# A change to a kernel

A Trainium2 kernel in raw Bass. Each change is traced through the code before it is run; then its result is given, and at the end why.

## The inputs

From the reference program:

~~~python
D_MODEL = 1024
BATCH = 1
SEQ = 128
DEPTH = 1
DEC_BATCH = 1
DEC_SEQ = 512
PAST_LEN = 128
F32 = jnp.float32
GRID_W = 64
D_MIX = 512
A_HEADS = 8
A_HD = 64
A_LORA_W = 64
A_LORA_A = 64
A_LORA_G = 128
B_HEADS = 8
B_HD = 64
WIN_R = 8
WIN_C = 16
C_GROUP = 16
C_GROUPS = D_MIX // C_GROUP
C_STATE = 64
N_EXPERTS = 64
TOP_K = 8
N_GROUPS = 8
TOPK_GROUPS = 4
D_EXPERT = 128
D_SHARED = 128
ROUTED_SCALE = 2.5
LN_EPS = 1e-5
GN_EPS = 64e-5
NEG = -1e30
Q_BLOCK = 128
DN_ALPHA = (2 * DEPTH) ** 0.25
DN_BETA = (8 * DEPTH) ** -0.25
A_COLS = 3 * D_MIX + 2 * A_LORA_W + 2 * A_LORA_A + A_LORA_G
IN_COLS = A_COLS + 3 * D_MIX + D_MIX + 3 * D_MODEL
kernel_name = 'hybrid_rwkv7_natten_s5_moe_diffusion_step'
~~~

The reference program's inputs, by name, type and shape:

~~~text
x_prompt: float32 [1, 128, 1024]
x_sample: float32 [1, 512, 1024]
c: float32 [1, 1024]
cache_na_k: float32 [1, 1, 8, 128, 64]
cache_na_v: float32 [1, 1, 8, 128, 64]
state_rwkv: float32 [1, 1, 2, 8, 64, 64]
state_s5_re: float32 [1, 1, 2, 32, 64]
state_s5_im: float32 [1, 1, 2, 32, 64]
c_ctx: float32 [1024]
w_ada: float32 [1, 1024, 6144]
b_ada: float32 [1, 6144]
w_in: float32 [1, 1024, 7040]
rwkv_mu: float32 [1, 1920]
rwkv_w0: float32 [1, 2, 512]
rwkv_w2: float32 [1, 2, 64, 512]
rwkv_a0: float32 [1, 2, 512]
rwkv_a2: float32 [1, 2, 64, 512]
rwkv_g2: float32 [1, 128, 512]
rwkv_kk: float32 [1, 512]
rwkv_ka: float32 [1, 512]
rwkv_rk: float32 [1, 512]
rwkv_gn_g: float32 [1, 512]
rwkv_gn_b: float32 [1, 512]
na_rpb: float32 [1, 8, 15, 31]
s5_a_re: float32 [1, 2, 32, 64]
s5_a_im: float32 [1, 2, 32, 64]
s5_log_dt: float32 [1, 2, 32]
s5_b_re: float32 [1, 32, 64, 16]
s5_b_im: float32 [1, 32, 64, 16]
s5_c_re: float32 [1, 32, 16, 64]
s5_c_im: float32 [1, 32, 16, 64]
s5_d: float32 [1, 512]
s5_w_glu: float32 [1, 512, 512]
s5_b_glu: float32 [1, 512]
w_branch: float32 [1, 3, 512, 1024]
w_out: float32 [1, 1024, 1024]
ln1_g: float32 [1, 1024]
ln1_b: float32 [1, 1024]
router_w: float32 [1, 1024, 64]
router_bias: float32 [1, 64]
exp_w_gate: float32 [1, 64, 1024, 128]
exp_w_up: float32 [1, 64, 1024, 128]
exp_w_down: float32 [1, 64, 128, 1024]
sh_w_gate: float32 [1, 1024, 128]
sh_w_up: float32 [1, 1024, 128]
sh_w_down: float32 [1, 128, 1024]
ln2_g: float32 [1, 1024]
ln2_b: float32 [1, 1024]
~~~

## The kernel

This version passes the check below. Parts that the changes do not touch are left out, as marked.

~~~python
import itertools
from contextlib import ExitStack
import concourse.bass as bass
from concourse import mybir
from concourse.alu_op_type import AluOpType as ALU
F32 = mybir.dt.float32
F32R = mybir.dt.float32r
I32 = mybir.dt.int32
U32 = mybir.dt.uint32
ACT = mybir.ActivationFunctionType
AX = mybir.AxisListType
ds = bass.ds
P = 128
D = 1024
# ... lines 15 to 19 left out
MT = MIX // P
HEADS, HD = 8, 64
# ... lines 22 to 24 left out
GRID_W, WIN_C, WIN_R = 64, 16, 8
# ... lines 26 to 92 left out
def s5_cmul(eng, link, out_re, out_im, xr, xi, yr, yi, t, negate_im=False):
# ... lines 94 to 106 left out
def front_phase(nc, m, a):
    with ExitStack() as ctx:
        def sb(name, shape, dt=F32):
            return ctx.enter_context(nc.sbuf_tensor(name, shape, dt))
        def pb(name, shape):
            return ctx.enter_context(nc.psum_tensor(name, shape, F32))
# ... lines 113 to 128 left out
        def s5b(name, shape):
            return s5c.enter_context(nc.sbuf_tensor(name, shape, F32))
# ... lines 131 to 139 left out
        rows = s5b("s5_rows", [P, P])
# ... lines 141 to 211 left out
        with nc.Block() as block:
# ... lines 213 to 377 left out
            def _(pe):
                mm, turn = nc.tensor.matmul, nc.tensor.transpose
# ... lines 380 to 662 left out
            def _(dve):
# ... lines 664 to 696 left out
                def power(lo, n, by):
                    for i in range(n):
                        fr, fi, xr, xi = pw[:, 0, by - 1], pw[:, 1, by - 1], pw[:, 0, i], pw[:, 1, i]
# ... lines 700 to 773 left out
                def masked(d, j4):
                    i = 4 * d + j4
                    mk = msk[:, d].rearrange("p t h -> p (t h)").unsqueeze(1).to_broadcast([P, 4, P])
# ... lines 777 to 781 left out
                    for e in range(2):
                        o = tt[:, 8 * j4 + e:8 * j4 + 8:2, :]
                        x = px[e][:].rearrange("p (j q) -> p j q", j=4)
                        if d == 0:
                            V.tensor_tensor(o, x, mk, ALU.mult).then_inc(m.s_t_sb, 1)
# ... lines 787 to 870 left out
                V.tensor_tensor(cm[:].rearrange("p (j c) -> p j c", c=2), ps_ad[:, 32:96].rearrange("p (j c) -> p j c", c=2),
                                m.pcol[:, b0 + 16:b0 + 48].unsqueeze(2).to_broadcast([P, ADA_LATE, 2]), ALU.add).then_inc(m.s_cm, 1)
# ... lines 873 to 875 left out
def s5_scan(nc, m, a):
    NSL = 2 * NC
    with ExitStack() as ctx:
        def sb(name, shape):
            return ctx.enter_context(nc.sbuf_tensor(name, shape, F32))
# ... lines 881 to 890 left out
        def pb(name, shape):
            return ctx.enter_context(nc.psum_tensor(name, shape, F32))
# ... lines 893 to 907 left out
        with nc.Block() as block:
# ... lines 909 to 967 left out
            def _(act):
                for n in range(8):
                    act.wait_ge(m.s_ut_mm, n + 1)
                    by_group = ut[0:NC, n // 2].rearrange("c (g s h) -> c s g h", g=8, s=CH)[:, 4 * (n % 2):4 * (n % 2) + 4]
                    nc.scalar.activation(by_group, ps_u[0:NC, n % 2].rearrange("c s (g h) -> c s g h", g=8),
                                         ACT.Identity).then_inc(m.s_ut_sb, 1)
                for n in range(8):
                    act.wait_ge(m.s_u_mm, n + 1)
                    nc.scalar.activation(u_sb[:, 4 * n:4 * n + 4, :], ps_u[:, n % 2, :, 0:NC], ACT.Identity).then_inc(m.s_u_sb, 1)
                for n in range(16):
                    c, d, j4 = n // 8, n // 4 % 2, n % 4
                    act.wait_ge(m.s_zz_mm, n + 1)
                    nc.scalar.activation(zz[:, c, 4 * j4:4 * j4 + 4, d * NC:(d + 1) * NC], ps_z[:, n % 4, :, 0:NC],
                                         ACT.Identity).then_inc(m.s_zz_sb, 1)
# ... lines 982 to 1020 left out
        with nc.Block() as block:
# ... lines 1022 to 1109 left out
            def _(act):
                def evict(j4):
                    act.wait_ge(m.s_y5_mm, 2 * j4 + 2)
                    nc.scalar.activation(by_token(j4, 1), y_out(j4, 1), ACT.Identity).then_inc(m.s_wt_sb, 1)
# ... lines 1114 to 1138 left out
def rwkv_phase(nc, m, a):
    with ExitStack() as ctx:
        def sb(name, shape):
            return ctx.enter_context(nc.sbuf_tensor(name, shape, F32))
# ... lines 1143 to 1207 left out
def attention_lane(nc, m, a, ctx):
# ... lines 1209 to 1211 left out
    def sb(name, shape):
        return ctx.enter_context(nc.sbuf_tensor(name, shape, F32))
# ... lines 1214 to 1243 left out
    def sp_lane(sp):
# ... lines 1245 to 1267 left out
        for i in range(NT + 1):
            yield
            if i:
                sp.wait_ge(m.n_yz, i)
                t = slice((i - 1) * P, i * P)
# ... lines 1273 to 1275 left out
    def pool_lane(pool):
# ... lines 1277 to 1280 left out
        for h in heads():
            for o in range(HSLOTS):
                if h + 1 < HEADS and o == 6:
                    pool.wait_ge(m.n_rev, 16 * (h + 2))
                    lo = rev[:, :, WIN_C:GRID_W]
                    nc.gpsimd.affine_select(out=lo, in_=lo, compare_op=ALU.is_ge, fill=NEG, base=WIN_C // 2 + GRID_W - WIN_C - 1,
# ... lines 1287 to 1292 left out
    def pe_lane(pe):
# ... lines 1294 to 1303 left out
        for h in range(HEADS):
            q, hr = h // 2, slice((h % 2) * HD, (h % 2 + 1) * HD)
            b, hc = q % 2, slice((h % 2) * HD, (h % 2 + 1) * HD)
# ... lines 1307 to 1345 left out
        V = nc.vector
# ... lines 1347 to 1388 left out
    def act_lane(act):
        A = nc.scalar.activation
        for o in range(HSLOTS):
            yield
        def out(h, i):
# ... lines 1394 to 1396 left out
            A(y_tok[:, i, h * HD:(h + 1) * HD], ps_y[:, P:P + HD], ACT.Identity, scale=rinv[:]).then_inc(m.n_o, 1)
        for h in range(HEADS):
            for i in range(NT):
# ... lines 1400 to 1404 left out
                sl = slice(0, TS + P) if i < QT else slice(TS, TS + P)
                A(p_sb[:, sl], s_sb[:, sl], ACT.Exp, bias=nmax[:], accum_out=rsum[:]).then_inc(m.n_ex, 1)
                yield
                if i < QT:
# ... lines 1409 to 1411 left out
                    A(pT[:, 0:TS], ps_x[:], ACT.Identity).then_inc(m.n_pA, 1)
# ... lines 1413 to 1415 left out
    return sp_lane, pool_lane, pe_lane, dve_lane, act_lane
def rwkv_units(nc, m, a):
# ... lines 1418 to 1423 stand in the diff
        sig, kd, bd, r_in, kk = (sb(x, [P, MT, P]) for x in ("ru_sig", "ru_kd", "ru_bd", "ru_r", "ru_kk"))
        rh, ah = (sb(x, [P, 2, MT, P]) for x in ("rc_r", "rc_a"))
        kh, bh, rkd = (sb(x, [P, MT, P]) for x in ("rc_k", "rc_b", "rc_rkd"))
        cs, dm, dp = (sb(x, [P, MT, P]) for x in ("rc_cs", "rc_dm", "rc_dp"))
        ex = sb("rc_ex", [P, 3, MT, P])
# ... lines 1429 to 1437 stand in the diff
        ys, yq = sb("rc_ys", [P, HEADS, HD]), sb("rc_yq", [P, HEADS, HD])
        mv = sb("rc_mv", [P, 4, HEADS])
        banks = ctx.enter_context(nc.psum_tensor("ps_c", [P, 4, MT, P], F32))
# ... lines 1441 to 1451 stand in the diff
        g_sp, g_pe, g_act = gate_lane(nc, m, a, ctx)
        t_sp, t_pool, t_pe, t_dve, t_act = attention_lane(nc, m, a, ctx)
        def chunk(n):
            i, d = n // 2, n % 2
# ... lines 1456 to 1464 stand in the diff
            @block.sync
            def _(sp):
                fill = Lane(t_sp(sp), g_sp(sp))
                def load(n):
                    t = slice(chunk(n) * P, (chunk(n) + 1) * P)
                    if n:
                        sp.wait_ge(m.c_d, n)
                        sp.wait_ge(m.c_stage, n)
                    for buf, u in ((sig, U_SIG + n % 2), (r_in, U_R), (kk, U_KK), (kd, U_KD + n % 2), (bd, U_BD + n % 2)):
                        sp.dma_start(buf[:], m.u_dram[u, :, :, t]).then_inc(m.c_sg if buf is sig else m.c_in, 16)
# ... lines 1475 to 1478 left out
                sp.dma_start(m.vt[:], m.vtok_dram.rearrange("t p c -> p t c")).then_inc(m.c_vt, 16)
                sp.dma_start(m.lg[:], m.lg_dram).then_inc(m.c_vt, 16)
# ... lines 1481 to 1491 left out
            def _(pe):
                mm = nc.tensor.matmul
                fill = Lane(t_pe(pe), g_pe(pe))
                fill(FILL_START)
                for n in range(UNITS):
# ... lines 1497 to 1523 stand in the diff
                        last.then_inc(m.c_kb_mm, 1)
                    fill(FILL_TURNED[1])
                    pe.wait_ge(m.c_kb, n * 2 + 1)
# ... lines 1527 to 1555 stand in the diff
                            for q in range(MT):
                                for e in range(2):
                                    last = mm(bank[2 + e][:, q, 0:HD], akt[:, e, q, :], vh(n, 2 * q + e), start=False, stop=(q == MT - 1))
                                    if q == MT - 1:
                                        last.then_inc(m.c_rh_mm, 1)
# ... lines 1561 to 1587 stand in the diff
                        for e in range(2):
                            mm(bank[2 + e][:, q, 0:HD], r_[half[e], q, :], sts[half[e], q, :], start=(q == 0), stop=False)
                    for q in range(MT):
# ... lines 1591 to 1603 stand in the diff
                            h = 2 * q + e
                            mm(s_ps[half[e], q, 0:HD], ktok[:, h * HD:(h + 1) * HD], vh(n, h), start=(q == 0), stop=False)
                    fill(FILL_STATE)
                    pe.wait_ge(m.c_un, n + 1)
                    for e in range(2):
                        for q in range(MT):
                            last = mm(bank[2 + e][:, q, 0:HD], rbt[:, e, q, :], un[:, e, q, :], start=False, stop=(q == MT - 1))
                        last.then_inc(m.c_y_mm, 1)
                    for q in range(MT):
                        for e in range(2):
                            h = 2 * q + e
                            last = mm(s_ps[half[e], q, 0:HD], btok[:, h * HD:(h + 1) * HD], un[:, e, q, :], start=False,
# ... lines 1616 to 1620 left out
            def _(dve):
                V = nc.vector
                fill = Lane(t_dve(dve), iter(()))
                def scans(n):
                    dve.wait_ge(m.c_sg, 16 * (n + 1))
                    if n:
                        dve.wait_ge(m.c_ex, n)
                    for q in range(MT):
                        last = V.tensor_tensor_scan(cs[:, q, :], ones[:], sig[:, q, :], 0.0, ALU.mult, ALU.add)
                    last.then_inc(m.c_cs, 1)
                    dve.wait_ge(m.c_cs, n * 2 + 1)
                    V.tensor_tensor(dm[:], cs[:], cs[:, :, P // 2 - 1:P // 2].to_broadcast([P, MT, P]), ALU.subtract).then_inc(m.c_cs, 1)
                    dve.wait_ge(m.c_cs, n * 2 + 2)
                    V.tensor_tensor(dp[:], dm[:], sig[:], ALU.subtract).then_inc(m.c_d, 1)
                def sums(n):
                    dve.wait_ge(m.c_y, n * 2 + 2)
# ... lines 1637 to 1639 left out
                def squares(n):
                    dve.wait_ge(m.c_sq, n + 1)
                    V.tensor_reduce(mv[:, 2], yq[:], AX.X, ALU.add).then_inc(m.c_sqs, 1)
# ... lines 1643 to 1651 stand in the diff
                fill(FILL_START)
                for n in range(UNITS):
                    d = n % 2
                    if n // 2 == STEPS:
                        V.memset(m.st[:, d], 0.0).then_inc(m.c_stz, 1)
                        dve.wait_ge(m.c_stz, d + 1)
# ... lines 1658 to 1675 stand in the diff
                                    bank[2][:, 0:1, 0:HEADS], ALU.add).then_inc(m.c_bo, 1)
                    if n:
                        squares(n - 1)
# ... lines 1679 to 1699 stand in the diff
                            if n:
                                dve.wait_ge(m.c_s_mm, n)
                            if n >= 2:
                                dve.wait_ge(m.c_st, n - 1)
                            dve.wait_ge(m.c_ex, n + 1)
                            V.tensor_tensor(sts[:], m.st[:, d], fs[:, d, 0].unsqueeze(2).to_broadcast([P, MT, HD]),
                                            ALU.mult).then_inc(m.c_sts, 1)
                        if j < LJ - 1:
# ... lines 1708 to 1710 left out
                    V.tensor_tensor(m.st[:, d], sts[:], s_ps[:, :, 0:HD], ALU.add).then_inc(m.c_s, 1)
                    dve.wait_ge(m.c_s, n + 1)
                    V.tensor_tensor(m.st[:, d], m.st[:, d], fs[:, d, 1].unsqueeze(2).to_broadcast([P, MT, HD]),
# ... lines 1714 to 1719 left out
            def _(act):
                A = nc.scalar.activation
                fill = Lane(t_act(act), g_act(act))
                def exps(n, k):
                    d, c = n % 2, DECAY_C
                    if k == 0:
                        act.wait_ge(m.c_d, n + 1)
                        if n:
                            act.wait_ge(m.c_stage, n)
# ... lines 1729 to 1734 left out
                    A(fs[:, d, d], cs[:, :, P // 2 - 1], ACT.Exp, scale=-c)
                    A(fs[:, d, 1 - d], dm[:, :, P - 1], ACT.Exp, scale=-c).then_inc(m.c_ex, 1)
                def squares(n):
                    act.wait_ge(m.c_yc, n + 1)
                    A(yq[:], ys[:], ACT.Square).then_inc(m.c_sq, 1)
                for k in range(3):
                    exps(0, k)
# ... lines 1742 to 1751 stand in the diff
                    fill(FILL_LAST + FILL_TURNED[0])
                    for b, out in ((2, ktok), (3, btok)):
                        act.wait_ge(m.c_kb_mm, n * 2 + b - 1)
# ... lines 1755 to 1765 stand in the diff
                                A(rhs[:, e], bank[2 + e][:, :, 0:HD], ACT.Identity).then_inc(m.c_rh, 1)
                            fill(FILL_RHS)
# ... lines 1768 to 1771 left out
                        if j < LJ - 1:
# ... lines 1773 to 1775 left out
                    A(un[:], u_ps, ACT.Identity, scale=-1.0).then_inc(m.c_un, 1)
# ... lines 1777 to 1779 left out
                    for e in range(2):
                        act.wait_ge(m.c_y_mm, n * 2 + e + 1)
                        A(ys[:, e:HEADS:2, :], bank[2 + e][:, :, 0:HD], ACT.Identity).then_inc(m.c_y, 1)
# ... lines 1783 to 1786 left out
            def _(pool):
                G = nc.gpsimd
                fill = Lane(t_pool(pool), iter(()))
                def hats(n):
                    d = n % 2
                    pool.wait_ge(m.c_ex, n + 1)
                    pool.wait_ge(m.c_in, 64 * (n + 1))
# ... lines 1794 to 1798 left out
                    G.tensor_tensor(bh[:], bd[:], ex[:, 1], ALU.mult).then_inc(m.c_ab, 1)
                    G.tensor_tensor(kh[:], kd[:], ex[:, 1], ALU.mult)
                    G.tensor_tensor(rh[:, d], r_in[:], ex[:, 0], ALU.mult)
                    G.tensor_tensor(rkd[:], r_in[:], kd[:], ALU.mult).then_inc(m.c_stage, 1)
                def centre(n):
                    pool.wait_ge(m.c_mu, n + 1)
                    G.tensor_tensor(ys[:], ys[:], mv[:, 1].unsqueeze(2).to_broadcast([P, HEADS, HD]), ALU.subtract).then_inc(m.c_yc, 1)
                def scaled(n):
# ... lines 1807 to 1809 left out
                    G.tensor_tensor(ys[:], ys[:], mv[:, 3].unsqueeze(2).to_broadcast([P, HEADS, HD]), ALU.mult).then_inc(m.c_nrm, 1)
# ... lines 1811 to 1817 left out
                for n in range(UNITS):
                    d = n % 2
                    if n:
# ... lines 1821 to 1838 stand in the diff
                            fill(FILL_MID)
                        if j == 4 and n + 1 < UNITS:
                            hats(n + 1)
                        if j < LJ - 1:
# ... lines 1843 to 1847 left out
def rwkv_finish(nc, m, a):
    with ExitStack() as ctx:
        def sb(name, shape):
            return ctx.enter_context(nc.sbuf_tensor(name, shape, F32))
# ... lines 1852 to 1861 left out
        with nc.Block() as block:
# ... lines 1863 to 1888 left out
            def _(pool):
                for t in range(NT):
                    nc.gpsimd.tensor_tensor(bv[:, t], m.vt[:, t].rearrange("p (h v) -> p h v", h=HEADS),
                                            m.bon[:, t].unsqueeze(2).to_broadcast([P, HEADS, HD]), ALU.mult).then_inc(m.f_bv, 1)
# ... lines 1893 to 1906 left out
            def _(act):
                for d in range(2):
                    act.wait_ge(m.f_s_mm, d + 1)
                    nc.scalar.activation(so[:, d].rearrange("v h k -> v (h k)"), ps_s[0:HD, d, :], ACT.Identity).then_inc(m.f_s, 1)
                for t in range(NT):
                    act.wait_ge(m.f_t_mm, t + 1)
                    nc.scalar.activation(ya[:, :, t * P:(t + 1) * P], ps_t[:, t % 2, :].rearrange("p (q c) -> p q c", q=MT),
                                         ACT.Identity).then_inc(m.f_t, 1)
# ... lines 1915 to 1918 left out
def merge_phase(nc, m, a):
# ... lines 1920 to 1924 left out
    with ExitStack() as c2:
        def sb2(name, shape, dt=F32):
            return c2.enter_context(nc.sbuf_tensor(name, shape, dt))
# ... lines 1928 to 1943 left out
        with nc.Block() as block:
            @block.sync
            def _(sp):
                for t, (n, f) in enumerate(ORDER):
# ... lines 1948 to 1963 left out
            def _(pool):
                G = nc.gpsimd
                for t in range(LAST):
# ... lines 1967 to 1969 left out
                    G.tensor_tensor(w_lo[:, t % 2], w[:, t % 4], w_hi[:, t % 2].bitcast(F32), ALU.subtract).then_inc(m.g_wlo, 1)
            @block.tensor
            def _(pe):
                for t in range(LAST):
# ... lines 1974 to 1979 left out
                    for o, sl in ((pb_0[:, b, 0:NH], slice(0, NH)), (pb_1[:, b, 0:NH], slice(NH, N))):
# ... lines 1981 to 1987 left out
            def _(act):
                A = nc.scalar.activation
                def rounded(t):
# ... lines 1991 to 1993 left out
                    A(w_hi[:, t % 2], w[:, t % 4], ACT.Identity).then_inc(m.g_whi, 1)
                def branch(b):
# ... lines 1996 to 1998 left out
                    A(y_hi[:, b % 2], y_in[:, b % 2], ACT.Identity).then_inc(m.g_yhi, 1)
                rounded(0)
                for k in range(MT):
                    act.wait_ge(y_quarter[k], 16)
                    A(y_hi[:, 0, k], y_in[:, 0, k], ACT.Identity).then_inc(m.g_yhi, 1)
# ... lines 2004 to 2015 left out
            def _(dve):
                V = nc.vector
                def branch(b):
                    dve.wait_ge(m.g_yhi, MT + b)
                    V.tensor_tensor(y_lo[:, b % 2], y_in[:, b % 2], y_hi[:, b % 2].bitcast(F32), ALU.subtract).then_inc(m.g_ylo, 1)
                for k in range(MT):
                    dve.wait_ge(m.g_yhi, k + 1)
                    V.tensor_tensor(y_lo[:, 0, k], y_in[:, 0, k], y_hi[:, 0, k].bitcast(F32), ALU.subtract).then_inc(m.g_ylo, 1)
                for t, (n, f) in enumerate(ORDER):
# ... lines 2025 to 2049 left out
def residual_router_phase(nc, m, a):
# ... lines 2051 to 2054 left out
    with ExitStack() as ctx:
        def sb(name, shape, dt=F32):
            return ctx.enter_context(nc.sbuf_tensor(name, shape, dt))
# ... lines 2058 to 2069 left out
        before, ones = sb("ro_before", [P, P]), sb("ro_ones", [P, P])
# ... lines 2071 to 2082 left out
        ps_c = ctx.enter_context(nc.psum_tensor("ps_rc", [P, NT + 1, E_N], F32))
        ps_j, ps_je = ps_t[:, 0, :], ps_t[:, 1, :]
        pg = {(0, 0): ps_o[:, 1, 0:TS], (1, 0): ps_o[:, 1, TS:2 * TS], (0, 1): ps_o[:, 0, 0:TP], (1, 1): ps_o[:, 0, TS:TS + TP]}
        halves = (slice(0, TS), slice(TS, N))
# ... lines 2087 to 2092 left out
        with nc.Block() as block:
# ... lines 2094 to 2108 left out
            def _(pool):
# ... lines 2110 to 2131 left out
                for c, sl in enumerate(halves):
# ... lines 2133 to 2140 left out
            def _(pe):
                mm = nc.tensor.matmul
                def project(t):
                    if t >= 2:
                        pe.wait_ge(m.o_tp, t - 1)
                    for h in range(2):
                        for k in range(FT):
                            last = mm(ps_o[:, t % 2, ts512(h)], mT[:, k, t * P:(t + 1) * P], wo[:, k, ts512(h)],
# ... lines 2149 to 2159 left out
                def logits(t):
# ... lines 2161 to 2165 left out
                    for k in range(KT):
                        last = mm(ps[:, t, :], m.h2T[:, k, t * P:(t + 1) * P], rw[:, k, :], start=(k == 0), stop=(k == KT - 1))
# ... lines 2168 to 2230 left out
            def _(act):
# ... lines 2232 to 2235 left out
                def turned(t):
                    for h in range(2):
                        act.wait_ge(m.o_t_mm, 2 * t + h + 1)
                        A(m.h2T[:, 4 * h:4 * h + 4, t * P:(t + 1) * P], ps_t[:, h].rearrange("p (k c) -> p k c", k=4),
                          ACT.Identity).then_inc(m.o_ht, 1)
# ... lines 2241 to 2252 left out
                for c, sl in enumerate(halves):
                    act.wait_ge(m.u_up, c + 1)
                    A(sg[:, sl], pg[0, c], ACT.Silu).then_inc(m.u_sg, 1)
                    A(hu[:, sl], pg[1, c], ACT.Identity).then_inc(m.u_hu, 1)
                for t in range(NT):
                    for n in (2 * t, 2 * t + 1):
                        act.wait_ge(m.u_dn, n + 1)
                        A(m.acc[:, n // 2, ts512(n % 2)], ps_o[:, (n // 2 + 1) % 2, ts512(n % 2)], ACT.Identity).then_inc(m.u_acc, 1)
            @block.vector
            def _(dve):
# ... lines 2263 to 2267 left out
                def residual(t):
# ... lines 2269 to 2274 left out
                    V.tensor_scalar(x, x, mv[:, t, 0:1], mv[:, t, 3:4], ALU.subtract, ALU.mult).then_inc(m.o_nrm, 1)
# ... lines 2276 to 2372 left out
def moe_phase(nc, m, a):
    with ExitStack() as ctx:
        def sb(name, shape, dt=F32):
            return ctx.enter_context(nc.sbuf_tensor(name, shape, dt))
# ... lines 2377 to 2402 left out
        with nc.Block() as block:
# ... lines 2404 to 2451 left out
            def _(pe):
                mm = nc.tensor.matmul
# ... lines 2454 to 2487 left out
            def _(act):
                def turned(s, n):
                    act.wait_ge(m.j_turn, n + 1)
                    wait(act, m.j_up, n - 1)
                    nc.scalar.activation(xT[:, s], ps_x[:, s].rearrange("p (k c) -> p k c", k=KT), ACT.Identity).then_inc(m.j_xt, 1)
# ... lines 2493 to 2509 left out
            def _(dve):
# ... lines 2511 to 2515 left out
                def rows(i, s):
# ... lines 2517 to 2538 left out
def combine_phase(nc, m, a):
    with ExitStack() as ctx:
        def sb(name, shape, dt=F32):
            return ctx.enter_context(nc.sbuf_tensor(name, shape, dt))
        NR, HALF, BYPE = 8, TOPK // 2, 6
        own = sb("cb_rows", [P, NR - 3, HALF, D])
        diag = sb("cb_diag", [P, 3, BYPE, P])
        rows = [own[:, r] for r in range(NR - 3)] + [m.xg[:]]
# ... lines 2547 to 2560 left out
        with nc.Block() as block:
            @block.sync
            def _(sp):
                y_tok = m.yj_dram.rearrange("(t p j) d -> t p j d", p=P, j=TOPK)
                for q in range(2 * NT):
# ... lines 2566 to 2571 left out
                    if q == 0:
                        sp.dma_start(rows[0][:, 0:HALF // 2], y_tok[0, :, 0:HALF // 2, :]).then_inc(m.e_first, 16)
# ... lines 2574 to 2645 left out
def build(nc, a):
# ... lines 2647 to 2661 left out
    with ExitStack() as ctx:
        m.phase_sems = []
        def sb(stack, name, shape):
            return stack.enter_context(nc.sbuf_tensor(name, shape, F32))
# ... lines 2666 to 2672 left out
            m.lev = sb(mixer, "lev", [P, 2, LEVELS, P])
# ... lines 2674 to 2743 left out
~~~

## The check

Each version is built for the chip and then run in the instruction-level simulator with its race detector on. The run must end, and the outputs must be finite and agree with the reference within bounds. A version can fail by a data race, a semaphore race, a deadlock, NaN or inf, wrong values, a read of memory that it has not written, or a refusal by the build. The simulator fills memory that was never written with NaN and refuses most reads of bytes that still belong to an earlier tile. The race detector takes semaphore waits and drains, with what follows from them, as order. Queue order serves between TensorE's matmuls and transposes, except in the row-tile case below; on another engine it does not order a compute instruction's write after an earlier compute instruction's read, whatever the distance. It also counts as data races, when nothing orders them, two engines on one PSUM bank and 32-partition quadrant, reads included; two matmuls from different row tiles of one tiling mode into one bank and quadrant; and two Pool instructions in which different Q7 cores both read or both write the same 16 partitions, the cores being counted from each operand's start partition. A wait on an engine's compute instruction covers its earlier compute instructions. Most reads of SBUF or PSUM bytes last written under another tensor's name are refused, padding included.

## Change 1, to the kernel above

~~~diff
--- before.py
+++ after.py
@@ -1418,6 +1418,7 @@
     STEPS = TS // P
     UNITS = 2 * (STEPS + 1)
     LJ = LEVELS - 1
+    SB = HD // 2
     with ExitStack() as ctx:
         def sb(name, shape):
             return ctx.enter_context(nc.sbuf_tensor(name, shape, F32))
@@ -1429,9 +1430,11 @@
         fs = sb("rc_fs", [P, 2, 2, MT])
         ones = sb("rc_ones", [P, P])
         akt, rkt, rbt = (sb(x, [P, 2, MT, P]) for x in ("rc_akt", "rc_rkt", "rc_rbt"))
-        lo, lc, xi, yi, yx, gg, lj = (sb(x, [P, 2, MT, HD]) for x in
-                                      ("rc_l", "rc_lc", "rc_x", "rc_y", "rc_yx", "rc_g", "rc_lj"))
-        levc, idc = sb("rc_lev", [P, 2, LJ, HD]), sb("rc_id", [P, HD])
+        lo, lc, gg, x64, yc64 = (sb(x, [P, 2, MT, HD]) for x in ("rc_l", "rc_lc", "rc_g", "rc_xh", "rc_yh"))
+        xi, yi = sb("rc_x", [P, 2, MT, SB]), sb("rc_y", [P, 2, MT, SB])
+        g32, lj = gg[:, :, :, 0:SB], gg[:, :, :, SB:HD]
+        yx = sb("rc_yx", [P, 2, 2, MT, HD])
+        levc, idc = sb("rc_lev", [P, 2, LJ - 1, SB]), sb("rc_id", [P, SB])
         ktok, btok = sb("rc_ktok", [P, MIX]), sb("rc_btok", [P, MIX])
         sts = sb("rc_sts", [P, MT, HD])
         rhs, un = sb("rc_rhs", [P, 2, MT, HD]), sb("rc_un", [P, 2, MT, HD])
@@ -1441,11 +1444,11 @@
         bank = [banks[:, i] for i in range(4)]
         u_ps = bank[0].rearrange("p q c -> p (q c)").rearrange("p (e q v) -> p e q v", e=2, q=MT)
         s_ps = bank[1]
-        (m.c_vt, m.c_sg, m.c_ab, m.c_in, m.c_one, m.c_cs, m.c_d, m.c_ex, m.c_stage, m.c_gr, m.c_L, m.c_gd, m.c_y1, m.c_xd, m.c_x1, m.c_lj, m.c_g,
+        (m.c_vt, m.c_sg, m.c_ab, m.c_in, m.c_one, m.c_cs, m.c_d, m.c_ex, m.c_stage, m.c_gr, m.c_L, m.c_gd, m.c_y1, m.c_xd, m.c_x1, m.c_exp, m.c_lj, m.c_g,
          m.c_gsb, m.c_yg, m.c_xg, m.c_yup, m.c_xup, m.c_kb_mm, m.c_kb, m.c_bo_mm, m.c_bo, m.c_stz, m.c_sts, m.c_rh_mm,
          m.c_rh, m.c_u_mm, m.c_un, m.c_y_mm, m.c_y, m.c_s_mm, m.c_s, m.c_st, m.c_sum, m.c_mu, m.c_yc, m.c_sq, m.c_sqs,
          m.c_var, m.c_pow, m.c_nrm, m.c_gn) = sems(
-            nc, m, "c_vt c_sg c_ab c_in c_one c_cs c_d c_ex c_stage c_gr c_L c_gd c_y1 c_xd c_x1 c_lj c_g c_gsb c_yg c_xg c_yup c_xup "
+            nc, m, "c_vt c_sg c_ab c_in c_one c_cs c_d c_ex c_stage c_gr c_L c_gd c_y1 c_xd c_x1 c_exp c_lj c_g c_gsb c_yg c_xg c_yup c_xup "
             "c_kb_mm c_kb c_bo_mm c_bo c_stz c_sts c_rh_mm c_rh c_u_mm c_un c_y_mm c_y c_s_mm c_s c_st c_sum c_mu c_yc "
             "c_sq c_sqs c_var c_pow c_nrm c_gn")
         m.a_q = sb("at_q", [P, 2, N])
@@ -1456,9 +1459,16 @@
             return i if d == 0 or i == STEPS else STEPS - 1 - i
         def bc4(x):
             return x.unsqueeze(1).to_broadcast([P, MT, x.shape[-1]])
+        def wide(x):
+            return x.unsqueeze(1).unsqueeze(1).to_broadcast([P, 2, MT, SB])
         half = [slice(e * HD, (e + 1) * HD) for e in range(2)]
         def coupling(d):
             return (half[1], half[0]) if d == 0 else (half[0], half[1])
+        quarter = [slice(c * SB, (c + 1) * SB) for c in range(4)]
+        def blocks(d):
+            return [(quarter[2 * b + 1 - d], quarter[2 * b + d]) for b in range(2)]
+        def within(block):
+            return slice(block.start % HD, block.start % HD + SB)
         def vh(n, h):
             return m.vt[:, chunk(n), h * HD:(h + 1) * HD]
         with nc.Block() as block:
@@ -1497,27 +1507,45 @@
                     d = n % 2
                     pe.wait_ge(m.c_ab, n + 1)
                     r_, a_, k_, b_ = rh[:, d], ah[:, d], kh[:], bh[:]
-                    for k, (l, r) in enumerate(((a_, b_), (b_, a_), (k_, a_), (k_, r_), (b_, r_))):
-                        if k == 0 and n:
-                            pe.wait_ge(m.c_un, n)
-                            pe.wait_ge(m.c_s, n)
-                        if k == 1 and n:
-                            pe.wait_ge(m.c_y, n * 2)
+                    rows, cols = coupling(d)
+                    if n:
+                        pe.wait_ge(m.c_un, n)
+                        pe.wait_ge(m.c_s, n)
+                    for q in range(MT):
+                        for c, own in enumerate(quarter):
+                            for e in range(2):
+                                both = b_[half[e], q, half[c // 2]].rearrange("p (s i) -> p s i", s=2)
+                                mm(bank[e][own, q, 0:HD].rearrange("p (s i) -> p s i", s=2), a_[half[e], q, own],
+                                   both if c % 2 == 0 else both[:, ::-1], start=True, stop=True)
+                    for q in range(MT):
+                        for e in range(2):
+                            last = mm(bank[e][rows, q, HD:P], a_[half[e], q, rows], b_[half[e], q, cols], start=True, stop=True)
+                            if q == MT - 1:
+                                last.then_inc(m.c_gr, 1)
+                    if n:
+                        pe.wait_ge(m.c_y, n * 2)
+                    for q in range(MT):
+                        for c, own in enumerate(quarter):
+                            for e in range(2):
+                                last = mm(bank[2 + e][own, q, 0:SB], b_[half[e], q, own], a_[half[e], q, own], start=True, stop=True)
+                                if q == MT - 1 and c == 3:
+                                    last.then_inc(m.c_gr, 1)
+                    for k, (l, r) in ((2, (k_, a_)), (3, (k_, r_)), (4, (b_, r_))):
                         if k == 2:
                             fill(FILL_GRAM)
                             pe.wait_ge(m.c_stage, n + 1)
-                            pe.wait_ge(m.c_L, n * 3 + 3)
+                            pe.wait_ge(m.c_L, n * 2 + 2)
                         if k == 4:
                             fill(FILL_LAST)
                         if k >= 3:
-                            pe.wait_ge(m.c_gd, n * 8 + 2 * k - 4)
+                            pe.wait_ge(m.c_gd, n * 7 + 2 * k - 5)
                         for q in range(MT):
                             for e in range(2):
                                 last = mm(bank[2 * (k % 2) + e][:, q, :], l[half[e], q, :], r[half[e], q, :], start=True, stop=True)
                                 if q == MT - 1:
                                     last.then_inc(m.c_gr, 1)
                     fill(FILL_TURNED[0])
-                    pe.wait_ge(m.c_gd, n * 8 + 6)
+                    pe.wait_ge(m.c_gd, n * 7 + 5)
                     for b, x in ((2, kh), (3, bh)):
                         for q in range(MT):
                             last = nc.tensor.transpose(bank[b][:, q, :], x[:, q, :], m.ident[:])
@@ -1527,29 +1555,32 @@
                     for q in range(MT):
                         last = mm(bank[2][:, 0, 2 * q:2 * q + 2], rkd[:, q, :], m.rkh[:, q, :], start=True, stop=True)
                     last.then_inc(m.c_bo_mm, 1)
-                    rows, cols = coupling(d)
                     for j in range(LJ):
-                        for g in range(2):
-                            c = n * (2 * LJ) + 2 * j + g
-                            if j < LJ - 1:
-                                pe.wait_ge(m.c_lj, n * (2 * LJ - 2) + 2 * j + g + 1)
-                            if j == 0:
-                                pe.wait_ge(m.c_y1, n * 2 + g + 1)
-                                pe.wait_ge(m.c_gd, n * 8 + 8)
-                            else:
-                                pe.wait_ge(m.c_yup, c - 1)
-                            for q in range(MT):
+                        if j < LJ - 2:
+                            pe.wait_ge(m.c_lj, n * (LJ - 2) + j + 1)
+                        if j == 0:
+                            pe.wait_ge(m.c_y1, n + 1)
+                            pe.wait_ge(m.c_gd, n * 7 + 7)
+                        else:
+                            pe.wait_ge(m.c_yup, n * LJ + j)
+                        if j == LJ - 1:
+                            pe.wait_ge(m.c_exp, n * 3 + 1)
+                        for q in range(MT):
+                            for e in range(2):
                                 if j == LJ - 1:
-                                    last = mm(bank[g][cols, q, 0:HD], lc[rows, g, q, :], yi[rows, g, q, :], start=True, stop=True)
+                                    last = mm(bank[e][cols, q, 0:HD], lc[rows, e, q, :], yx[rows, d, e, q, :], start=True, stop=True)
+                                elif j == LJ - 2:
+                                    for r32, c32 in blocks(d):
+                                        last = mm(bank[e][c32, q, 0:SB], lo[r32, e, q, SB:HD], yi[r32, e, q, :], start=True, stop=True)
                                 else:
-                                    for b in half:
-                                        last = mm(bank[g][b, q, 0:HD], lj[b, g, q, :], yi[b, g, q, :], start=True, stop=True)
-                            last.then_inc(m.c_g, 1)
+                                    for b in quarter:
+                                        last = mm(bank[e][b, q, 0:SB], lj[b, e, q, :], yi[b, e, q, :], start=True, stop=True)
+                        last.then_inc(m.c_g, 1)
                         if j == LJ - 1:
                             if n == 0:
                                 pe.wait_ge(m.c_vt, 32)
                             pe.wait_ge(m.c_sts, n + 1)
-                            pe.wait_ge(m.c_xup, (n + 1) * (2 * LJ - 2))
+                            pe.wait_ge(m.c_xup, (n + 1) * (LJ - 1))
                             for q in range(MT):
                                 for e in range(2):
                                     mm(bank[2 + e][:, q, 0:HD], a_[half[e], q, :], sts[half[e], q, :], start=(q == 0), stop=False)
@@ -1561,27 +1592,36 @@
                             fill(FILL_RHS)
                         else:
                             fill(FILL_MID)
-                        for g in range(2):
-                            c = n * (2 * LJ) + 2 * j + g
-                            pe.wait_ge(m.c_gsb, c + 1)
-                            if j == 0:
-                                pe.wait_ge(m.c_x1, n * 2 + g + 1)
-                                if g == 0:
-                                    pe.wait_ge(m.c_bo, n + 1)
+                        pe.wait_ge(m.c_gsb, n * LJ + j + 1)
+                        if j == 0:
+                            pe.wait_ge(m.c_x1, n + 1)
+                            pe.wait_ge(m.c_bo, n + 1)
+                            pe.wait_ge(m.c_kb, n * 2 + 2)
+                        else:
+                            pe.wait_ge(m.c_xup, n * (LJ - 1) + j)
+                        if j == LJ - 1:
+                            pe.wait_ge(m.c_exp, n * 3 + 3)
+                        for q in range(MT):
+                            for e in range(2):
+                                if j == LJ - 1:
+                                    last = mm(bank[e][cols, q, 0:HD], x64[cols, e, q, :], gg[cols, e, q, :], start=True, stop=True)
+                                elif j == LJ - 2:
+                                    for r32, c32 in blocks(d):
+                                        last = mm(bank[e][c32, q, 0:SB], xi[c32, e, q, :], g32[c32, e, q, :], start=True, stop=True)
                                 else:
-                                    pe.wait_ge(m.c_kb, n * 2 + 2)
-                            else:
-                                pe.wait_ge(m.c_xup, n * (2 * LJ - 2) + 2 * j - 2 + g + 1)
+                                    for b in quarter:
+                                        last = mm(bank[e][b, q, 0:SB], xi[b, e, q, :], g32[b, e, q, :], start=True, stop=True)
+                        last.then_inc(m.c_yg, 1)
+                        if j < LJ - 1:
                             for q in range(MT):
-                                for b in half if j < LJ - 1 else (cols,):
-                                    last = mm(bank[g][b, q, 0:HD], xi[b, g, q, :], gg[b, g, q, :], start=True, stop=True)
-                            last.then_inc(m.c_yg, 1)
-                            if j < LJ - 1:
-                                for q in range(MT):
-                                    for b in half:
-                                        last = mm(bank[2 + g][b, q, 0:HD], gg[b, g, q, :], xi[b, g, q, :], start=True, stop=True)
-                                last.then_inc(m.c_xg, 1)
-                        if j < LJ - 1:
+                                for e in range(2):
+                                    if j == LJ - 2:
+                                        r32, c32 = blocks(d)[cols.start // HD]
+                                        last = mm(bank[2 + e][r32, q, 0:SB], g32[c32, e, q, :], xi[c32, e, q, :], start=True, stop=True)
+                                    else:
+                                        for b in quarter:
+                                            last = mm(bank[2 + e][b, q, 0:SB], g32[b, e, q, :], xi[b, e, q, :], start=True, stop=True)
+                            last.then_inc(m.c_xg, 1)
                             fill(FILL_LEVEL)
                     pe.wait_ge(m.c_rh, n * 2 + 2)
                     for q in range(MT):
@@ -1591,13 +1631,13 @@
                         for e in range(2):
                             mm(bank[2 + e][:, q, 0:HD], rkt[:, e, q, :], vh(n, 2 * q + e), start=False, stop=False)
                     fill(FILL_SOLVE)
-                    pe.wait_ge(m.c_yup, (n + 1) * (2 * LJ))
+                    pe.wait_ge(m.c_yup, (n + 1) * LJ)
                     for e in range(2):
                         for q in range(MT):
-                            mm(u_ps[cols, e, q, :], yi[cols, e, q, :], rhs[cols, e, q, :], start=True, stop=True)
+                            mm(u_ps[cols, e, q, :], yc64[cols, e, q, :], rhs[cols, e, q, :], start=True, stop=True)
                     for e in range(2):
                         for q in range(MT):
-                            last = mm(u_ps[rows, e, q, :], yx[:, e, q, :], rhs[:, e, q, :], start=True, stop=True)
+                            last = mm(u_ps[rows, e, q, :], yx[:, d, e, q, :], rhs[:, e, q, :], start=True, stop=True)
                     last.then_inc(m.c_u_mm, 1)
                     for q in range(MT):
                         for e in range(2):
@@ -1643,9 +1683,12 @@
                     dve.wait_ge(m.c_sqs, n + 1)
                     V.tensor_scalar(mv[:, 3], mv[:, 2], 1.0 / HD, GN_EPS, ALU.mult, ALU.add).then_inc(m.c_var, 1)
                 V.memset(m.yo[:], 0.0)
-                for b in half:
-                    V.tensor_copy(levc[b], m.lev[b, :, 0:LJ, b])
+                for b in quarter:
+                    V.tensor_copy(levc[b], m.lev[b, :, 0:LJ - 1, b])
                     V.tensor_copy(idc[b], m.ident[b, b])
+                V.memset(yx[:], 0.0)
+                V.memset(yc64[:], 0.0)
+                V.memset(x64[:], 0.0)
                 V.memset(ones[:], 1.0).then_inc(m.c_one, 1)
                 dve.wait_ge(m.c_one, 1)
                 scans(0)
@@ -1658,18 +1701,19 @@
                     if n:
                         sums(n - 1)
                     dve.wait_ge(m.c_gr, n * 10 + 4)
-                    for b in half:
-                        mk = levc[b, 1 - d, 0].unsqueeze(1).unsqueeze(1).to_broadcast([HD, 2, MT, HD])
-                        V.tensor_tensor(yi[b], banks[b, 2:4, :, b], mk, ALU.mult).then_inc(m.c_gd, 1)
+                    if n:
+                        dve.wait_ge(m.c_exp, n * 3)
+                    mk = wide(levc[:, 1 - d, 0])
+                    V.tensor_tensor(yi[:], banks[:, 2:4, :, 0:SB], mk, ALU.mult).then_inc(m.c_gd, 1)
                     fill(FILL_GRAM)
                     for k, out in ((2, akt), (3, rkt), (4, rbt)):
                         mk = m.smask[:, 1 - d] if k == 2 else m.imask[:, 1 - d]
                         dve.wait_ge(m.c_gr, n * 10 + 2 * k + 2)
                         for e in range(2):
                             V.tensor_tensor(out[:, e], bank[2 * (k % 2) + e][:], bc4(mk), ALU.mult).then_inc(m.c_gd, 1)
-                    dve.wait_ge(m.c_gd, n * 8 + 2)
-                    for e in range(2):
-                        V.tensor_tensor(yi[:, e], yi[:, e], bc4(idc[:]), ALU.add).then_inc(m.c_y1, 1)
+                    dve.wait_ge(m.c_gd, n * 7 + 1)
+                    V.tensor_tensor(yi[:], yi[:], wide(idc[:]),
+                                    ALU.add).then_inc(m.c_y1, 1)
                     fill(FILL_LAST + FILL_TURNED)
                     dve.wait_ge(m.c_bo_mm, n + 1)
                     V.tensor_tensor(m.bon[:, chunk(n):chunk(n) + 1, :], m.bon[:, chunk(n):chunk(n) + 1, :],
@@ -1679,21 +1723,25 @@
                     for j in range(LJ):
                         if j < LJ - 1:
                             fill(FILL_MID)
-                        for g in range(2):
-                            c = n * (2 * LJ) + 2 * j + g
-                            rows, cols = coupling(d)
-                            if j == LJ - 1:
-                                dve.wait_ge(m.c_yup, c - 1)
-                                V.tensor_copy(yx[rows, g], yi[rows, g])
-                            dve.wait_ge(m.c_yg, c + 1)
+                        rows, cols = coupling(d)
+                        dve.wait_ge(m.c_yg, n * LJ + j + 1)
+                        if j < LJ - 2:
                             if j == 0:
-                                dve.wait_ge(m.c_y1, n * 2 + g + 1)
-                            if j == LJ - 1:
-                                V.tensor_scalar(yx[cols, g], bank[g][cols, :, 0:HD], -1.0, None, ALU.mult).then_inc(m.c_yup, 1)
-                            else:
-                                V.tensor_tensor(yi[:, g], yi[:, g], bank[g][:, :, 0:HD], ALU.subtract).then_inc(m.c_yup, 1)
-                                dve.wait_ge(m.c_xg, n * (2 * LJ - 2) + 2 * j + g + 1)
-                                V.tensor_tensor(xi[:, g], xi[:, g], bank[2 + g][:, :, 0:HD], ALU.subtract).then_inc(m.c_xup, 1)
+                                dve.wait_ge(m.c_y1, n + 1)
+                            V.tensor_tensor(yi[:], yi[:], banks[:, 0:2, :, 0:SB], ALU.subtract).then_inc(m.c_yup, 1)
+                            dve.wait_ge(m.c_xg, n * (LJ - 1) + j + 1)
+                            V.tensor_tensor(xi[:], xi[:], banks[:, 2:4, :, 0:SB], ALU.subtract).then_inc(m.c_xup, 1)
+                        elif j == LJ - 2:
+                            of_rows, of_cols = blocks(d)[rows.start // HD], blocks(d)[cols.start // HD]
+                            V.tensor_scalar(yx[of_rows[1], d, :, :, within(of_rows[0])], banks[of_rows[1], 0:2, :, 0:SB], -1.0, None,
+                                            ALU.mult)
+                            V.tensor_scalar(yc64[of_cols[1], :, :, within(of_cols[0])], banks[of_cols[1], 0:2, :, 0:SB], -1.0, None,
+                                            ALU.mult).then_inc(m.c_yup, 1)
+                            dve.wait_ge(m.c_xg, n * (LJ - 1) + j + 1)
+                            V.tensor_scalar(x64[of_cols[0], :, :, within(of_cols[1])], banks[of_cols[0], 2:4, :, 0:SB], -1.0, None,
+                                            ALU.mult).then_inc(m.c_xup, 1)
+                        else:
+                            V.tensor_scalar(yx[cols, d], banks[cols, 0:2, :, 0:HD], -1.0, None, ALU.mult).then_inc(m.c_yup, 1)
                         if j == 0 and n + 1 < UNITS:
                             scans(n + 1)
                         if j == 1:
@@ -1742,10 +1790,9 @@
                 fill(FILL_START)
                 for n in range(UNITS):
                     act.wait_ge(m.c_gr, n * 10 + 2)
-                    for b in half:
-                        A(lo[b], banks[b, 0:2, :, b], ACT.Identity).then_inc(m.c_L, 1)
+                    A(lo[:], banks[:, 0:2, :, 0:HD], ACT.Identity).then_inc(m.c_L, 1)
                     rows, cols = coupling(n % 2)
-                    A(lc[rows], banks[rows, 0:2, :, cols], ACT.Identity).then_inc(m.c_L, 1)
+                    A(lc[rows], banks[rows, 0:2, :, HD:P], ACT.Identity).then_inc(m.c_L, 1)
                     fill(FILL_GRAM)
                     if n:
                         squares(n - 1)
@@ -1755,11 +1802,11 @@
                         A(out[:], bank[b][:].rearrange("p q c -> p (q c)"), ACT.Identity).then_inc(m.c_kb, 1)
                     fill(FILL_TURNED[1])
                     for j in range(LJ):
-                        for g in range(2):
-                            c = n * (2 * LJ) + 2 * j + g
-                            act.wait_ge(m.c_g, c + 1)
-                            b = cols if j == LJ - 1 else slice(0, P)
-                            A(gg[b, g], bank[g][b, :, 0:HD], ACT.Identity).then_inc(m.c_gsb, 1)
+                        act.wait_ge(m.c_g, n * LJ + j + 1)
+                        if j == LJ - 1:
+                            A(gg[cols], banks[cols, 0:2, :, 0:HD], ACT.Identity).then_inc(m.c_gsb, 1)
+                        else:
+                            A(g32, banks[:, 0:2, :, 0:SB], ACT.Identity).then_inc(m.c_gsb, 1)
                         if j == LJ - 1:
                             for e in range(2):
                                 act.wait_ge(m.c_rh_mm, n * 2 + 2)
@@ -1821,18 +1868,29 @@
                         centre(n - 1)
                     if n == 0:
                         pool.wait_ge(m.c_one, 1)
-                    pool.wait_ge(m.c_L, n * 3 + 2)
-                    for e in range(2):
-                        G.tensor_tensor(xi[:, e], lo[:, e], bc4(levc[:, d, 0]), ALU.mult).then_inc(m.c_xd, 1)
-                        pool.wait_ge(m.c_xd, n * 2 + e + 1)
-                        G.tensor_tensor(xi[:, e], xi[:, e], bc4(idc[:]), ALU.add).then_inc(m.c_x1, 1)
+                    pool.wait_ge(m.c_L, n * 2 + 1)
+                    G.tensor_tensor(xi[:], lo[:, :, :, 0:SB], wide(levc[:, d, 0]), ALU.mult).then_inc(m.c_xd, 1)
+                    pool.wait_ge(m.c_xd, n + 1)
+                    G.tensor_tensor(xi[:], xi[:], wide(idc[:]), ALU.add).then_inc(m.c_x1, 1)
                     fill(FILL_GRAM + FILL_LAST + FILL_TURNED)
                     for j in range(LJ):
-                        for g in range(2 if j < LJ - 1 else 0):
-                            c = n * (2 * LJ) + 2 * j + g
+                        if j < LJ - 2:
                             if j:
-                                pool.wait_ge(m.c_g, c - 1)
-                            G.tensor_tensor(lj[:, g], lo[:, g], bc4(levc[:, d, j + 1]), ALU.mult).then_inc(m.c_lj, 1)
+                                pool.wait_ge(m.c_g, n * LJ + j)
+                            G.tensor_tensor(lj, lo[:, :, :, 0:SB], wide(levc[:, d, j + 1]), ALU.mult).then_inc(m.c_lj, 1)
+                        if j == LJ - 2:
+                            rows, cols = coupling(d)
+                            pool.wait_ge(m.c_yup, n * LJ + j)
+                            for b in blocks(d)[rows.start // HD]:
+                                last = G.tensor_copy(yx[b, d, :, :, within(b)], yi[b])
+                            last.then_inc(m.c_exp, 1)
+                            for b in blocks(d)[cols.start // HD]:
+                                last = G.tensor_copy(yc64[b, :, :, within(b)], yi[b])
+                            last.then_inc(m.c_exp, 1)
+                            pool.wait_ge(m.c_xup, n * (LJ - 1) + j)
+                            for b in blocks(d)[cols.start // HD]:
+                                last = G.tensor_copy(x64[b, :, :, within(b)], xi[b])
+                            last.then_inc(m.c_exp, 1)
                         if j == 1 and n:
                             scaled(n - 1)
                         if j < LJ - 1:
~~~

### Trace

1. The hunks, in order.
- 1418: adds `SB` = 32.
- 1429: `xi`, `yi` shrink to [P,2,4,32]. `yx` gains a direction axis. `x64` and `yc64` are new. `g32` and `lj` become the two column halves of `gg`. `levc` and `idc` become 32 wide.
- 1441: adds `c_exp`.
- 1456: adds `wide`, `quarter`, `blocks`, `within`.
- 1497: PE Gram products by 32-column tiles. `c_L` and `c_gd` waits are recounted.
- 1527, 1561: PE levels, with `g` merged and 32×32 matmuls into `bank[e]` and `bank[2+e]`.
- 1591: the solve reads `yc64` and `yx[:, d]`.
- 1643 to 1679: DVE set-up, masks and updates.
- 1742, 1755: ACT evictions into `lo`, `lc`, `g32`, `gg`.
- 1821: Pool `xi`, `lj`, and copies into `yx`, `yc64`, `x64`.

2. Counts per unit.
- `c_gr`: 2+2+6 = 10, matching the waits `n*10+2`, `+4`, `+2k+2`.
- `c_gd`: 1+6 = 7. k=3 overwrites banks 2,3 after `n*7+1` (the `yi` read). k=4 overwrites banks 0,1 after `n*7+3` (akt). The transposes wait for +5 and level 0 for +7.
- `c_L`: 2. `c_yup`, `c_g`, `c_gsb`, `c_yg`: LJ each. `c_xup`, `c_xg`: LJ-1. `c_lj`: LJ-2. `c_exp`: 3.
- `LEVELS` is not printed. Every target is reachable, and Pool's `c_yup` wait of `n*LJ+LJ-2` needs only DVE level LJ-3. No cycle appears.

3. Do the Gram matmuls put two row tiles into one bank and quadrant? The operand `a_[half[e], q, own]` has row tile 64e and writes `bank[e]`, so each bank sees one row tile. The same holds for `bank[2 + e]`. `both[:, ::-1]` is a negative step on a free dimension of the moving operand; the Trainium skill does not say whether TensorE accepts it, so the build there stays open.

4. Level matmuls, j < LJ-2. `bank[e][b, q, 0:SB]` takes operands at partitions `b`, so row tile c writes quadrant c only. At j = LJ-2 with d=0, `blocks(0)` = [(32:64, 0:32), (96:128, 64:96)].
- G matmul: row tile 32 writes quadrant 0, row tile 96 writes quadrant 2.
- The next matmuls `mm(bank[e][c32...], xi[c32], g32[c32])` write quadrant 0 from row tile 0, a different row tile. `pe.wait_ge(m.c_gsb, n*LJ+j+1)` lies between them, and `c_gsb` follows ACT's wait on `c_g`.
- The G matmul follows the previous level's YG via `c_yup`.
- `bank[2+e][r32]` from row tile c32 follows level LJ-3 via `c_xup n*(LJ-1)+j`.
Each change of row tile within one bank and quadrant has a wait in front of it.

5. ACT and DVE on the PSUM banks. ACT reads banks 0,1 after `c_g`, PE rewrites them after `c_gsb`, DVE reads after `c_yg`, and PE rewrites after `c_yup`. At j = LJ-2 ACT reads all 128 partitions, two quadrants being stale. Those columns were written under `ps_c` at earlier levels, are finite, and only `g32[c32]` is consumed.

6. The alias in `gg`. Pool writes `lj` (columns 32:64) and ACT writes `g32` (0:32), which are disjoint. At j = LJ-1 ACT writes `gg[cols]` over all 64 columns, after `c_g`, which comes after PE's last `lj` read. In unit n+1, Pool's j=0 write of `lj` has no `c_g` wait, but it follows `c_L` ≥ (n+1)*2+1. That comes from ACT after `c_gr`, incremented by PE matmuls later than unit n's reads of `gg`, and ACT's `c_L` covers its earlier `gg` write. The chain holds.

7. Pool's writes of `yx`, `yc64`, `x64`. The DVE memsets precede `c_one`, which Pool waits on at n=0. Earlier PE reads are covered by the `c_L` chain of step 6. DVE's j = LJ-2 writes go to `yx[of_rows[1], d, :, :, within(of_rows[0])]`: for d=0, partitions 64:96, columns 32:64. Pool writes (96:128, 32:64) and (64:96, 0:32). The blocks are disjoint, and the fourth stays zero. `yc64` and `x64` change triangle with d: for d=0 `yc64` gets (0:32, 32:64); for d=1, cols = 64:128, other partitions. No stale off-diagonal block results.

8. Write after read on `yi` and `xi`. DVE rewrites `yi` after `c_exp` ≥ n*3. Pool's `xi[:]` write in unit n+1 follows its own copy read of `xi` on the same queue. That copy increments `c_exp` +3, PE waits on it, and the `c_L` chain returns to Pool, which orders them.

9. The Pool copies against each other. The check counts as a race two Pool instructions in which different Q7 cores both read or both write the same 16 partitions, with cores counted from each operand's start partition. The Trainium skill, "GPSIMD Engine Reference", warns that consecutive Pool instructions do not synchronise the cores. The old Pool operands all started at partition 0; the new ones start at 0, 32, 64 and 96.
- d=0 copies: `yi[96:128]`, `yi[64:96]`, `yi[32:64]`, `yi[0:32]`. Each partition range of `yi` is read once, and the destinations are on matching, distinct ranges.
- `xi[32:64]` is read by cores 0,1 counted from 32. The earlier full-width instruction `G.tensor_tensor(xi[:], xi[:], wide(idc[:]), ALU.add)` used cores 2,3 there. It increments `c_x1`; PE waits on it, then come `c_xg`, DVE `c_xup`, and Pool's `c_xup` wait. Ordered.

10. Does the rule reach across tensors? It is stated on partitions, not bytes.
- `yc64[32:64]` and `x64[32:64]` are written with the same core numbering, so the cores agree.
- The neighbour before the copies is the j = LJ-3 `lj` instruction, full width. It increments `c_lj`; PE waits, then `c_yg`, DVE's `c_yup` ≥ n*LJ+LJ-2, and Pool's wait. It is complete.
- `hats(n+1)` at j == 4 issues full-width Pool instructions with no such chain.
- With 128-token chunks, masks for block sizes 1 to 16 fill `levc` with LJ-1 = 5 entries, so LJ = 6 and LJ-2 = 4.
- The copies and `hats(n+1)` therefore share j = 4. After the `x64` copies comes `hats(1)`, which waits on `c_ex` and `c_in`. Those derive from `scans(1)` at DVE j=0, and none derives from `c_exp`.
- `G.tensor_copy(x64[32:64...], xi[32:64])` reads and writes partitions 32:48 with core 0. `G.tensor_tensor(bh[:], bd[:], ex[:, 1])` reads and writes them with core 2. No printed wait separates the two.
- Lines 1794 to 1798 and some of the attention fill waits are left out, but they predate `c_exp`, cannot name it and likely carry no chain from the copies.

11. Values. The Gram layout puts the diagonal block in columns 0:32 and the sibling block in 32:64 through the reversal. `lo[r32, e, q, SB:HD]` reads that sibling block, consistent with `blocks`. No index fault shows.

12. Weighing. Counts, banks and aliases close. The unclosed item is step 10: in unit 0 the offset Pool copies run unordered beside the full-width `hats(1)` products, with different cores on the same partitions. A refusal of the reversed operand would come earlier but rests on unknown builder behaviour. The forecast is a data race between Pool instructions.

Verdict before the run: it fails with a data race (chance of passing: 27 in 100).

### Result

The version failed with a data race.

~~~text
RaceCondition: Serialization hazard (Pool instruction with Q7 core 0 reading SBUF partitions 32-47 then Pool instruction with Q7 core 2 reading SBUF partitions 32-47): the earlier instruction is Pool instruction #112 and engine Pool is only synchronized with Pool instructions through #107 when the current instruction issues; two Q7 cores both reading, or both writing, the same 16 SBUF partitions at the same time can corrupt data and hang the Pool engine (seen on trn2 hardware). Make the Pool engine wait for the earlier instruction's completion before it issues the current one.
Earlier instruction:
I-14225 :  PL TensorCopy wait:S[c_xup]>=4 out=[dt.float32@rc_xh_set+16416:[[512, 32], [64, 8], [1, 32]]] in=[dt.float32@rc_x_set+8192:[[256, 32], [1, 256]]] 
Current instruction:
I-14230 :  PL TensorTensor wait:S[c_bo_mm]>=1 out=[dt.float32@rc_a_set+512:[[1024, 128], [1, 512]]] in=[dt.float32@ru_kk_set:[[512, 128], [1, 512]], dt.float32@rc_ex_set+1024:[[1536, 128], [1, 512]]] op=AluOpType.mult 
~~~

## Trying a fix

Step 10 holds: #112 is unit 0's `x64[32:64]` copy (`c_xup>=4`), core 0 on 32-47; I-14230, likely `hats(1)`, uses core 2, synchronized only through #107. Pool must await its copies before `fill(FILL_MID)`, and await earlier fill work before them; a counted `memset` supplies that.

~~~diff
--- before.py
+++ after.py
@@ -1558,5 +1558,5 @@
                     for j in range(LJ):
                         if j < LJ - 2:
-                            pe.wait_ge(m.c_lj, n * (LJ - 2) + j + 1)
+                            pe.wait_ge(m.c_lj, n * (LJ - 1) + j + 1)
                         if j == 0:
                             pe.wait_ge(m.c_y1, n + 1)
@@ -1882,4 +1882,6 @@
                             rows, cols = coupling(d)
                             pool.wait_ge(m.c_yup, n * LJ + j)
+                            G.memset(lj[:, 0, 0, 0:1], 0.0).then_inc(m.c_lj, 1)
+                            pool.wait_ge(m.c_lj, (n + 1) * (LJ - 1))
                             for b in blocks(d)[rows.start // HD]:
                                 last = G.tensor_copy(yx[b, d, :, :, within(b)], yi[b])
@@ -1892,4 +1894,5 @@
                                 last = G.tensor_copy(x64[b, :, :, within(b)], xi[b])
                             last.then_inc(m.c_exp, 1)
+                            pool.wait_ge(m.c_exp, (n + 1) * 3)
                         if j == 1 and n:
                             scaled(n - 1)
~~~

The `c_exp` wait completes every offset copy before fills or `hats`. The `memset` wait completes earlier Pool work before the copies. It makes `c_lj` LJ-1 per unit, which PE's new target matches; PE's last `lj` read precedes `c_yup`, and ACT's overwrite follows `c_exp` and `c_g`. Both self-waits are reachable and no tensor is added. A hidden fault in later units or in the solve remains possible, but a pass is likelier. Chance of passing: 78 in 100.

The patched version passed the check.

The run confirms that ordering the copies cures the reported pair, though the patched version was not run on a chip. The `c_exp` wait gives up Pool's overlap of its copies with fills and `hats(n + 1)`. The `memset` guard was not tested alone. It rests on left-out fill placement: only the printed `affine_select` shows Pool fill work, so "Pool must await" fills before the copies is unproven.

## Why change 1 failed

The deciding rule comes from the check and the message: two unordered Pool instructions race when different Q7 cores read, or write, the same 16 partitions, with cores counted from each operand's start partition. Before the change the printed Pool compute operands all started at partition 0, so each core kept its own partitions.

On trn2, two Q7 cores both reading or both writing the same 16 partitions at once have been seen to corrupt data and hang the engine. Whether they meet depends on timing, and this version was not run on a chip.

The trace in hindsight. Step 10 decided it. It named the `bh` product as partner; the message names the product of `kk` and `ex[:, 2]` into `ah[:, 1]`, likely in the left-out lines of `hats`.

One clause of step 10 is false: "Those derive from `scans(1)`". Only `c_ex` ≥ 2 does. `c_in` ≥ 128 comes from `load(1)`, which waits on `c_d` ≥ 1 from `scans(0)` and `c_stage` ≥ 1.

LJ = 6 was inferred, as `LEVELS` is unprinted; the `c_xup` target in the message confirms it. Step 9's "all started at partition 0" and step 10's dismissal of the fill waits rested partly on left-out lines. Step 10 also calls the `lj` product of level LJ-3 the neighbour before the copies. That level's `fill(FILL_MID)` comes between them and may issue Pool work, which its "It is complete" does not cover.

Step 3's doubt is settled for the build: it accepted `both[:, ::-1]`, which the patched version keeps. The trace named no second fault, and the patched version's run showed none.

To carry over. When a change adds or moves a Pool compute instruction, number its cores from each operand's start partition and compare them with the Pool instructions before and after it, on any tensor. Where different cores both read, or both write, the same 16 partitions, look for an explicit Pool drain between the two, or a wait chain that returns to Pool from the earlier instruction's completion, before the later one issues.
